# A change to a kernel

A Trainium2 kernel in Tile. Each change is traced through the code before it is run; then its result is given, and at the end why.

## The inputs

From the reference program:

~~~python
D_MODEL = 1024
BATCH = 1
SEQ = 512
DEPTH = 1
GRID_W = 64
CTX_LEN = 256
HEAD_DIM = 64
N_HEADS = 16
N_KV_HEADS = 4
GROUP = N_HEADS // N_KV_HEADS
ATTN_W = N_HEADS * HEAD_DIM
KV_W = N_KV_HEADS * HEAD_DIM
WINDOW = 128
ATTN_BLOCK = 128
ATTN_SCALE = HEAD_DIM ** -0.5
ROPE_BASE = 10000.0
ROPE_PAIRS = HEAD_DIM // 4
POOL_WINDOWS = (2, 4, 8, 16)
N_POOL_GROUPS = len(POOL_WINDOWS)
POOL_W = D_MODEL
POOL_GROUP_W = POOL_W // N_POOL_GROUPS
IN_W = ATTN_W + 2 * KV_W + POOL_W + 2 * D_MODEL
SPLIT_POINTS = (ATTN_W, ATTN_W + KV_W, ATTN_W + 2 * KV_W,
                ATTN_W + 2 * KV_W + POOL_W, ATTN_W + 2 * KV_W + POOL_W + D_MODEL)
N_EXPERTS = 32
TOP_K = 4
D_FF = D_MODEL
SWIGLU_ALPHA = 1.702
SWIGLU_LIMIT = 7.0
EXPERT_BLOCK = 128
NORM_EPS = 1e-5
NEG_INF = -1e30
kernel_name = 'hybrid_dit_gqa_pool_moe_block'
_drawn_inputs = setup_inputs
def setup_inputs(seed: int = 0) -> dict:
    key = jax.random.key(seed)
    ks = jax.random.split(key, 24)
    def nrm(k, shape, scale):
        return jax.random.normal(k, shape, jnp.float32) * scale
    D = D_MODEL
    return {
        'x': nrm(ks[0], (BATCH, SEQ, D), 1.0),
        'c': nrm(ks[1], (BATCH, D), 1.0),
        'ctx': nrm(ks[2], (BATCH, CTX_LEN, D), 1.0),
        'c_ctx': nrm(ks[3], (D,), 1.0),
        'w_ada': nrm(ks[4], (DEPTH, D, 6 * D), 0.5 * D ** -0.5),
        'b_ada': nrm(ks[5], (DEPTH, 6 * D), 0.02),
        'norm1_g': 1.0 + nrm(ks[6], (DEPTH, D), 0.02),
        'norm2_g': 1.0 + nrm(ks[7], (DEPTH, D), 0.02),
        'w_in': nrm(ks[8], (DEPTH, D, IN_W), D ** -0.5),
        'b_in': nrm(ks[9], (DEPTH, IN_W), 0.02),
        'attn_sink': nrm(ks[10], (DEPTH, N_HEADS), 0.5),
        'w_pool': nrm(ks[11], (DEPTH, N_POOL_GROUPS, POOL_GROUP_W, POOL_GROUP_W), POOL_GROUP_W ** -0.5),
        'pool_scale': 1.0 + nrm(ks[12], (DEPTH, POOL_W), 0.02),
        'w_attn_br': nrm(ks[13], (DEPTH, ATTN_W, D), ATTN_W ** -0.5),
        'w_pool_br': nrm(ks[14], (DEPTH, POOL_W, D), POOL_W ** -0.5),
        'w_out': nrm(ks[15], (DEPTH, D, D), D ** -0.5),
        'w_router': nrm(ks[16], (DEPTH, D, N_EXPERTS), D ** -0.5),
        'b_router': nrm(ks[17], (DEPTH, N_EXPERTS), 0.01),
        'w_gu': nrm(ks[18], (DEPTH, N_EXPERTS, D, 2 * D_FF), D ** -0.5),
        'b_gu': nrm(ks[19], (DEPTH, N_EXPERTS, 2 * D_FF), 0.02),
        'w_down': nrm(ks[20], (DEPTH, N_EXPERTS, D_FF, D), D_FF ** -0.5),
        'b_down': nrm(ks[21], (DEPTH, N_EXPERTS, D), 0.02),
        'final_g': 1.0 + nrm(ks[22], (D,), 0.02),
    }
def setup_inputs(seed=0):
    import zlib
    import numpy as np
    out = dict(_drawn_inputs(seed))
    spreads = {}
    factors = {'ctx': 3.335,
     'norm1_g': 8.0,
     'norm2_g': 19.682,
     'b_in': 6.552,
     'attn_sink': 8.0,
     'pool_scale': 7.963,
     'b_router': 48.84,
     'b_gu': 42.091,
     'b_down': 64.0,
     'final_g': 8.326}
    for name, (base, spread) in spreads.items():
        noise = np.random.default_rng([zlib.crc32(name.encode()), seed]).standard_normal(out[name].shape)
        drawn = base * np.exp(spread * noise) if base else spread * noise
        out[name] = __import__('jax').numpy.asarray(drawn.astype(out[name].dtype))
    for name, factor in factors.items():
        out[name] = (out[name] * factor).astype(out[name].dtype)
    return out
~~~

## The kernel

This version passes the check below. Parts that the changes do not touch are left out, as marked.

~~~python
from functools import partial
from contextlib import ExitStack
import numpy as np
import concourse.bass as bass
import concourse.tile as tile
from concourse import mybir
from concourse._compat import with_exitstack
F32 = mybir.dt.float32
F32R = mybir.dt.float32r
BF = mybir.dt.bfloat16
I32 = mybir.dt.int32
U32 = mybir.dt.uint32
# ... lines 13 to 15 left out
P = 128
D = 1024
L = 512
LC = 256
KT = D // P
NT = L // P
NTC = LC // P
HD = 64
NKV = 4
# ... lines 25 to 27 left out
NE = 32
TOPK = 4
CAP = 96
NBL = -(-L // CAP) - 1
MAXB = L * TOPK // CAP
LIMIT = 7.0
ALPHA = 1.702
# ... lines 35 to 38 left out
OQ, OK, OV, OU, OGA, OGP = 0, 1024, 1280, 1536, 2560, 3584
R_C, R_CC, R_N1, R_PS, R_BIN, R_BADA, R_END = 0, 8, 16, 24, 32, 68, 108
def shape_constants():
    pos = np.arange(L)
# ... lines 43 to 54 left out
    for g, w in enumerate(POOL_W):
        lo = np.clip(pos - w // 2, 0, L)
        hi = np.clip(pos + w // 2, 0, L)
# ... lines 58 to 60 left out
def body(ctx, tc, x, c, cx, c_ctx, w_ada, b_ada, norm1_g, norm2_g, w_in, b_in, attn_sink, w_pool,
# ... lines 62 to 70 left out
    w_gu, b_gu, w_down, b_down = w_gu[0], b_gu[0], w_down[0], b_down[0]
    out = out[0]
    cp = ctx.enter_context(tc.tile_pool(name="cp", bufs=1))
    sp = ctx.enter_context(tc.tile_pool(name="sp", bufs=1))
    wk = ctx.enter_context(tc.tile_pool(name="wk", bufs=1))
    ps = ctx.enter_context(tc.tile_pool(name="ps", bufs=1, space=bass.MemoryType.PSUM))
    dp = ctx.enter_context(tc.tile_pool(name="dp", bufs=1, space=bass.MemoryType.DRAM))
    def slot(i, shape, dt, name):
        return sp.tile(shape, dt, tag=f"s{i}", name=name)
    wac = {"i": 0}
    def wa(shape, dt, name, i=None):
        if i is None:
            i = wac["i"] % 2
            wac["i"] += 1
        return wk.tile(shape, dt, tag=f"wa{i}", bufs=1, name=name)
    def wb(shape, dt, name):
        return wk.tile(shape, dt, tag="wb", bufs=5, name=name)
    def small(shape, dt, name, bufs=4):
        return wk.tile(shape, dt, tag=f"sm_{name}", bufs=bufs, name=name)
    def ps_s(name):
        return ps.tile([P, 1024], F32, tag="S", bufs=2, name=name)
# ... lines 92 to 97 left out
    def split(hi, lo, raw, eng="act"):
# ... lines 99 to 105 left out
    def mm3(o, lh, ll, rh, rl, n, last=True, first=True):
# ... lines 107 to 113 left out
    ident = cp.tile([P, P], F32, name="ident")
    dve.tensor_scalar(ident, jp, 0.0, None, op0=ALU.is_equal)
# ... lines 116 to 135 left out
        raw = slot(RD[ring["r"] % len(RD)], [P, KT, 256], F32, name)
# ... lines 137 to 139 left out
    def hw(shape, dt, name):
        return wk.tile(shape, dt, tag="hw", bufs=4, name=name)
    def halves(raw, m, eng="act"):
        hi = hw([P, KT, P], F32R, "whi")
        lo = hw([P, KT, P], F32R, "wlo")
# ... lines 145 to 160 left out
    bv = wk.tile([1, 256], F32, tag="tv", bufs=1, name="bv")
# ... lines 162 to 167 left out
        act.activation(t, pt, AF.Identity, bias=bcol(off, m), scale=1.0)
# ... lines 169 to 183 left out
    def x_load(i):
        src = x if i < 2 else cx
        r0 = i * 256 if i < 2 else 0
        nc.sync.dma_start(xt[i], src[r0:r0 + 256].rearrange("(t p) n -> p t n", p=P))
    def wada_load(j):
        for part in (1, 0):
            i = (13, 14, 15, "wa", "wa")[(2 * j + 1 - part) % 5]
            raw = wa([P, KT, 256], F32, "wada") if i == "wa" else slot(i, [P, KT, 256], F32, "wada")
            c0 = part * D + j * 256
# ... lines 193 to 203 left out
        raw = wad.pop((j, 1))
# ... lines 205 to 341 left out
    def k_mm(m):
        wh, wl = kw[m]
# ... lines 344 to 378 left out
    def ada_load(q, s_):
        c0 = 2 * D + q * 256
        raw = slot(s_, [P, KT, 256], F32, "wada2")
# ... lines 382 to 394 left out
    def ada_out(q, raw):
        part, cc = divmod(q, 4)
# ... lines 397 to 462 left out
    def b_out1(U):
        U["tv"] = wk.tile([64, L], F32, tag="tv", bufs=1, name="tv")
# ... lines 465 to 483 left out
    post, lazy, due, cnt = [], [], [], [0]
# ... lines 485 to 560 left out
    tiles, srcs = [], []
# ... lines 562 to 566 left out
    for g in range(NKV):
        if g + 1 < NKV:
            c0 = OQ + (g + 1) * 256
            add_pair(w_in[:, c0:c0 + 256], [q_epi(g + 1, m) for m in range(2)])
        for _ in range(2):
            c0 = (OGA, OGP)[gi // KT] + (gi % KT) * P
# ... lines 573 to 578 left out
    def s_split(i, part):
# ... lines 580 to 585 left out
        hi, lo = wsp[i]
        src = raws[r][:, k, m * P:(m + 1) * P]
        act.copy(hi[:, k], src)
        def f():
            pool.tensor_sub(lo[:, k], src, hi[:, k].bitcast(F32))
            if part == 1 and m == 1:
                s_load(r + 2)
            wdone[i] = wdone.get(i, 0) + 1
        f()
    def stream():
        for i, (r, m, epi) in enumerate(tiles):
            while wdone.get(i, 0) < 2:
                run_lazy(1)
            hi, lo = wsp.pop(i)
            pt = ps_b("PJ", "fps")
            n = 0
            for k in range(KT):
                for a, b in ((hi, hxa(0)), (lo, hxa(0)), (hi, hxa(1))):
# ... lines 604 to 623 left out
    at = [None] * NKV
    with tc.manual_schedule():
# ... lines 626 to 638 left out
        act.activation(es0, nsink[:, 0:1], AF.Exp, scale=1.0)
        kput1 = k_epi(1, *kp1)
        qp1 = q_mm(1, *wq1)
        qs_[0] = slot(18, [P, GRP, L], F32R, "qs")
# ... lines 643 to 649 left out
        due.extend((KD + i, f) for i, f in enumerate(kput1))
        st = stream()
        wtot = sum(FPW) * sum(UW.get(u, 1.0) for u in range(NU + 1))
        nmm, wsum, tot = 0, 0.0, len(tiles) * 3 * KT
        A = Bu = Bp = None
        for u in range(NU + 2):
            Bp, Bu, A = Bu, A, (unit(u) if u < NU else None)
            g, n = divmod(u, 4)
            if u < NU and n == 0:
                if g + 1 < NKV:
                    qs_[g + 1] = slot(18 + (g + 1) % 2, [P, GRP, L], F32R, "qs")
            for k in range(SL):
                run_post()
                if Bu and Bu["n"] == 0 and k == 3:
                    at[Bu["g"]] = slot(4 + Bu["g"], [P, 2, 2, L], F32R, f"at{Bu['g']}")
                if A and k < GRP:
                    A["S", k] = ps_s("S")
                    att_scores(A["S", k], qs_[g], A["g"], A["n"], k, A["lo"], A["nl"])
# ... lines 668 to 674 left out
                q = ada_at.get(u - 1)
                if k == 5 and q is not None:
# ... lines 677 to 683 left out
                if A and 1 <= k <= GRP:
                    a_exp(A, k - 1, A.pop(("S", k - 1)))
# ... lines 686 to 695 left out
                for d in [d for d in due if d[0] <= cnt[0]]:
                    lazy.append(d[1])
                    due.remove(d)
                if k == 5 and q is not None:
# ... lines 700 to 702 left out
                if k == 0 and q is not None:
                    for kk in ADN[k]:
                        ada_mul_d(araw[q], kk)
                q = ada_at.get(u)
                if k and q is not None:
                    if k == 3:
                        ada_mul_p(araw[q])
                    for kk in ADN[k]:
                        ada_mul_d(araw[q], kk)
                wsum += FPW[k] * UW.get(u, 1.0)
# ... lines 713 to 724 left out
        lazy.extend(f for _, f in due)
        run_lazy(99)
    qs = qs_[3]
    if "kk" in dbg:
        for v in range(2):
            nc.sync.dma_start(dbg["kk"][v, :, :, 0:L], kkx[v].bitcast(F32))
            nc.sync.dma_start(dbg["kk"][v, :, :, L:], kkc[:, v].bitcast(F32))
# ... lines 732 to 734 left out
    if "at" in dbg:
        for g in range(NKV):
            nc.sync.dma_start(dbg["at"][g], at[g].bitcast(F32))
        return
    def bc_row(ap1d, n):
        return bass.AP(tensor=ap1d.tensor, offset=ap1d.offset, ap=[[0, P], [1, n]])
    inv = [slot(("17a", "17b")[i], [P, 2, L], F32, "inv") for i in range(2)]
    for i in range(2):
        nc.sync.dma_start(inv[i].rearrange("p g l -> p (g l)"),
                          bass.AP(tensor=cinv_t.tensor, offset=cinv_t.offset + 2 * i * L, ap=[[0, P], [1, 2 * L]]))
    po = [None] * 4
    mix = []
    def mix_g(g, df, wph, wpl):
        pg = slot(13 + g, [P, 2, 2, L], F32R, f"po{g}")
        po[g] = pg
        for m in range(2):
            ms = slice(m * P, (m + 1) * P)
# ... lines 752 to 755 left out
            act.activation(pg[:, 0, m, :], pt, AF.Copy, bias=0.0, scale=sc)
            dve.scalar_tensor_tensor(pg[:, 1, m, :], pt, sc, pg[:, 0, m, :].bitcast(F32),
                                     op0=ALU.mult, op1=ALU.subtract)
    for g, w in list(enumerate(POOL_W))[::-1]:
        raw = load_w(w_in[:, OU + g * 256:OU + (g + 1) * 256], "wu_")
        wpr = wk.tile([P, 2, 256], F32, tag="pl", bufs=3, name="wpr")
        nc.sync.dma_start(wpr, w_pool[g].rearrange("(k p) n -> p k n", p=P))
        wph = wk.tile([P, 2, 256], F32R, tag="ph", bufs=3, name="wph")
        wpl = wk.tile([P, 2, 256], F32R, tag="pl", bufs=3, name="wpl")
        split(wph, wpl, wpr)
        df = slot(18 + g % 2, [P, 2, 2, L], F32R, "diff")
        for m in range(2):
            wh, wl = halves(raw, m)
            pt = ps_any("ups")
            mm3(pt, wh, wl, hxa(0), hxa(1), KT)
            buf = wa([P, 3, L + 2 * PAD], F32, "ubuf")
# ... lines 772 to 774 left out
            act.activation(up[:, PAD:PAD + L], pt, AF.Identity, bias=bcol(OU, 2 * g + m), scale=1.0)
# ... lines 776 to 788 left out
        if mix:
            mix.pop()()
# ... lines 791 to 793 left out
    rowb = [wa([P, 2, D], F32, f"rowb{i}") for i in range(2)]
    g1b, s2b, t2b = rowb[0][:, 0], rowb[0][:, 1], rowb[1][:, 0]
    mg0 = [slot(("17a", "17b")[v], [P, 2, L], F32R, f"mg0{v}") for v in range(2)]
    mg = [slot(18 + i, [P, 2, 2, L], F32R, f"mg{i}") for i in range(2)]
    mgx = [[wk.tile([P, L], F32R, tag=("ph", "pl")[v], bufs=3, name="mgx") for m in range(2)]
# ... lines 799 to 803 left out
    ga_t = [slot(i, [P, 4, L], F32, f"gatedA{i}") for i in range(2)]
    def br_load(c8):
        wbr, cc = (w_attn_br, w_pool_br)[c8 // 4], c8 % 4
        return load_w(wbr[:, cc * 256:(cc + 1) * 256], "wbr_")
    def br_gate(mm):
        sg_ = wb([P, L], F32, "sg")
# ... lines 810 to 818 left out
    def wo_load(i):
        src = w_out[:, i * 256:(i + 1) * 256]
        if i > 1:
            return load_w(src, "wo")
        raw = slot(2 + i, [P, KT, 256], F32, "wo")
        nc.sync.dma_start(raw, src.rearrange("(k p) n -> p k n", p=P))
        return raw
    def wo_split(i, j):
        if j == 0:
            wsh[i] = slot((4, 6, 2, 0)[i], [P, KT, 256], F32R, f"woh{i}")
            ws[i] = slot((5, 7, 3, 1)[i], [P, KT, 256], F32R, f"wol{i}")
        k = slice(4 * j, 4 * j + 4)
        split(wsh[i][:, k], ws[i][:, k], wor[i][:, k])
    raw, braw, sgs = None, br_load(0), br_gate(0)
    adas = {NADA: ada_load(NADA, 2), NADA + 1: ada_load(NADA + 1, 3)}
    for dst, part in ((g1b, 2), (t2b, 3)):
        nc.sync.dma_start(dst, bc_row(adad[part - 2], D))
    for i in range(2 * KT):
# ... lines 837 to 843 left out
        act.activation(sg_, sg_, AF.Sigmoid)
        wh, wl = halves(raw, i % 2)
        pt = ps_any("brps")
        src = at if i < KT else po
        mm3(pt, wh, wl, hsel(src, 0), hsel(src, 1), KT)
        (fin_a if i < KT else fin_p)(i % KT, pt, sg_)
        if i == 1:
            mix.pop()()
        if i == 4:
            nc.sync.dma_start(s2b, bc_row(adad[2], D))
# ... lines 854 to 863 left out
        if q < 16:
# ... lines 865 to 867 left out
            else:
                ada_out(q, adas.pop(q))
# ... lines 870 to 880 left out
    h2d = dp.tile([L, D], F32, name="h2d")
    acc = dp.tile([L, D], F32, name="acc")
    for j in range(2):
        wo_split(3, j)
    n2row = hw([P, D], F32, "n2row")
# ... lines 886 to 889 left out
    dve.tensor_scalar(s2b, s2b, 1.0, None, op0=ALU.add)
    nc.sync.dma_start(n2row, bc_row(norm2_g[0], D))
    dve.tensor_mul(s2b, s2b, n2row)
    iota32 = cp.tile([P, NE], F32, name="iota32")
    pool.iota(iota32, pattern=[[1, NE]], base=0, channel_multiplier=0, allow_small_or_imprecise_dtypes=True)
    iota128 = cp.tile([P, P], F32, name="iota128")
    pool.iota(iota128, pattern=[[1, P]], base=1, channel_multiplier=0, allow_small_or_imprecise_dtypes=True)
    pcol = cp.tile([NE, 1], F32, name="pcol")
    pool.iota(pcol, pattern=[[0, 1]], base=0, channel_multiplier=1, allow_small_or_imprecise_dtypes=True)
    tokc = cp.tile([P, NT], F32, name="tokc")
    pool.iota(tokc, pattern=[[P, NT]], base=-int(BIG), channel_multiplier=1,
# ... lines 901 to 907 left out
    Mb = cp.tile([P, NT, NE], BF, name="Mb")
    G = cp.tile([P, NT, NE], F32, name="G")
    rank1 = cp.tile([P, NT, NE], F32, name="rank1")
    ss4 = cp.tile([P, NT, 4], F32, name="ss4")
    ss2 = cp.tile([P, NT], F32, name="ss2")
    rs2 = cp.tile([P, NT], F32, name="rs2")
    X1, H2, TK = [None] * NT, [None] * NT, [None] * NT
    ht = slot(16, [P, 2, KT, P], F32, "h2T")
    def w_load(t):
        xh = slot(13 + t % 3, [P, 2, D], F32, "xh")
        X1[t], H2[t] = xh[:, 0], xh[:, 1]
        nc.sync.dma_start(X1[t], x[t * P:(t + 1) * P])
    def n2_s(t, i):
        cs = slice(i * 256, (i + 1) * 256)
        dve.tensor_mul(H2[t][:, cs], X1[t][:, cs], s2b[:, cs])
    def w_out_q(t, i, late=False):
        ts, cs = slice(t * P, (t + 1) * P), slice(i * 256, (i + 1) * 256)
# ... lines 925 to 930 left out
        jk = wb([P, 256], F32, "jk")
# ... lines 932 to 937 left out
    def n2_h(t):
        h2 = H2[t]
        for i in range(2):
            cs = slice(i * L, (i + 1) * L)
            dve.scalar_tensor_tensor(h2[:, cs], h2[:, cs], rs2[:, t:t + 1], t2b[:, cs], op0=ALU.mult,
                                     op1=ALU.add)
# ... lines 944 to 947 left out
    def h2tr(t):
        h2, hv = H2[t], ht[:, t % 2]
        for i in range(2):
            pt = ps_s("h2ps")[:, 0:L]
            for k in range(4):
                pe.transpose(pt[:, k * P:(k + 1) * P], h2[:, (4 * i + k) * P:(4 * i + k + 1) * P], ident)
            act.copy(hv[:, 4 * i:4 * i + 4, :].rearrange("p k t -> p (k t)"), pt)
    def lgt(t):
# ... lines 956 to 959 left out
        lt_ = wk.tile([NE, P], F32, tag="ot", bufs=1, name="lgT")
        act.activation(lt_, pl_[0:NE, 0:P], AF.Identity, bias=br, scale=1.0)
        TK[t] = pl_, lt_
    def lgt_t(t):
        pl_, lt_ = TK[t]
        pe.transpose(pl_[:, P:P + NE], lt_, ident[0:NE, 0:NE])
# ... lines 966 to 969 left out
    def topk(*ts):
# ... lines 971 to 973 left out
        for k, t in enumerate(ts):
# ... lines 975 to 977 left out
        dve.tensor_scalar(nv, v8[:, :, 0], -1.0, None, op0=ALU.mult)
        ex = small([P, 2, TOPK], F32, "ex", 2)[:, 0:n]
        sm = small([P, 2], F32, "sm", 2)[:, 0:n]
        for k in range(n):
            act.activation(ex[:, k], v8[:, k, 0:TOPK], AF.Exp, bias=nv[:, k:k + 1], scale=1.0,
                           accum_out=sm[:, k:k + 1])
        oh4 = wb([P, 2, TOPK, NE], F32, "oh4")[:, 0:n]
        for k in range(n):
            dve.tensor_tensor(oh4[:, k], iota32[:, None, :].to_broadcast([P, TOPK, NE]),
                              i8[:, k, 0:TOPK, None].to_broadcast([P, TOPK, NE]), op=ALU.is_equal)
# ... lines 988 to 991 left out
    def tab_rank(t, eng):
        oh4 = TK[t][5][:, 0]
        bt = tab["b", t] = wb([P, TOPK, 3, NE], F32R, "tabB")
        dve.tensor_scalar(bt[:, :, 0, :], oh4, tokc[:, t:t + 1], None, op0=ALU.mult)
        rj = small([P, TOPK], F32, "rj", 2)
        tmp = wb([P, TOPK, NE], F32, "tabR")
        dve.tensor_mul(tmp, oh4, rank1[:, t, None, :].to_broadcast([P, TOPK, NE]))
        dve.reduce_sum(rj, tmp, axis=AX.X)
        at_ = tab["a", t] = wb([P, TOPK, CAP], F32R, "tabA")
        for j in range(TOPK):
            eng.tensor_scalar(at_[:, j, :], iota128[:, 0:CAP], rj[:, j:j + 1], None, op0=ALU.is_equal)
    def gates(t):
        a, b, n, sm, ex, oh4 = TK[t]
        dve.reciprocal(sm, sm)
        dve.tensor_mul(ex, ex, sm[:, :, None].to_broadcast([P, n, TOPK]))
        dve.tensor_mul(oh4, oh4, ex[:, :, :, None].to_broadcast([P, n, TOPK, NE]))
# ... lines 1008 to 1013 left out
    def tab_mm(t):
# ... lines 1015 to 1017 left out
        for j in range(TOPK):
            pe.matmul(tab["ps"][0:CAP, 0:3 * NE], tab["a", t][:, j, :],
                      tab["b", t][:, j].rearrange("p c e -> p (c e)"),
                      start=t == 0 and j == 0, stop=t == NT - 1 and j == TOPK - 1)
    def tab_out():
        o = tab["ps"][0:CAP, 0:3 * NE].rearrange("p (c e) -> p c e", c=3)
        dve.tensor_scalar(igs[0:CAP], o[:, 0, :], BIG, None, op0=ALU.add)
    def tab_gt():
        o = tab["ps"][0:CAP, 0:3 * NE].rearrange("p (c e) -> p c e", c=3)
        dve.reduce_sum(gts[0:CAP], o[:, 1:3, :].rearrange("p c e -> p e c"), axis=AX.X)
        dve.tensor_scalar(ltok[0:CAP], o[:, 0, NE - 1:NE], BIG, None, op0=ALU.add)
    def rnk(t):
        pr = ps_any("rkps")
        for tt in range(t):
# ... lines 1032 to 1055 stand in the diff
    g2r = hw([P, D], F32, "g2r")
    nc.sync.dma_start(g2r, bc_row(adad[3], D))
    ltok = cp.tile([P, 1], F32, name="ltok")
    def gather(ig):
        xg = xgb[mr["x"] % 2][0:CAP]
        mr["x"] += 1
        pool.indirect_dma_start(out=xg, out_offset=None, in_=h2d,
                                in_offset=bass.IndirectOffsetOnAxis(ap=ig, axis=0),
                                bounds_check=L - 1, oob_is_err=False)
        return xg
    def dyn_gather(dr, dc):
        oh = wk.tile([P, NT, CAP], F32R, tag="ph", bufs=3, name="oh")
        for t in range(NT):
            pool.tensor_scalar(oh[:, t, :], iota128[:, 0:CAP], dr[:, t:t + 1], None, op0=ALU.is_equal)
        sl = ps_b("PT", "slps")
        for t in range(NT):
            pe.matmul(sl[0:CAP, 0:4], oh[:, t, :], dc[:, t, :], start=t == 0, stop=t == NT - 1)
        ig = small([P, 1], I32, "ig")[0:CAP]
        dve.tensor_scalar(ig, sl[0:CAP, 0:1], BIG, None, op0=ALU.add)
        gt = small([P, 1], F32, "gt")[0:CAP]
        dve.reduce_sum(gt, sl[0:CAP, 2:4], axis=AX.X)
        return gather(ig), ig, gt
    def trans_split(src, hi, lo):
        pt = ps_b("PT", "trps")
        for k in range(4):
            pe.transpose(pt[:, k * CAP:(k + 1) * CAP], src[:, k * P:(k + 1) * P], ident[0:CAP, 0:CAP])
        split(hi, lo, pt[:, 0:4 * CAP].rearrange("p (k s) -> p k s", k=4))
    def prep_x(xg, i, xT):
        ks = slice(4 * i, 4 * i + 4)
# ... lines 1085 to 1099 stand in the diff
                                compute_op=ALU.add)
    bdn = []
    idt = cp.tile([P, NT], I32, name="idt")
    pool.iota(idt, pattern=[[P, NT]], base=0, channel_multiplier=1)
    abt = {}
    def f_gT():
        for i in range(2):
            bdn.append(wk.tile([NE, L], F32, tag="pl", bufs=3, name="bdn"))
            nc.sync.dma_start(bdn[i], b_down[:, i * L:(i + 1) * L])
        abt["gT"] = wk.tile([NE, L], F32, tag="pl", bufs=3, name="gT")
        pt = ps_b("PT", "gTps")
        for t in range(NT):
            pe.transpose(pt[0:NE, t * P:(t + 1) * P], G[:, t, :], ident)
        act.copy(abt["gT"], pt[0:NE, :])
    def f_abm(t, i):
        pt = ps_b("PT", "abps")
        pe.matmul(pt, abt["gT"][:, t * P:(t + 1) * P], bdn[i], start=True, stop=True)
        abt["ps"] = pt
    def f_abv(t, i):
        if i == 0:
            abt["y"] = hw([P, D], F32, "y")
# ... lines 1121 to 1180 stand in the diff
        cs = slice(n * L, (n + 1) * L)
        dve.scalar_tensor_tensor(st["y"][:, cs], st["dn"][n], st["gt"], g2r[0:CAP, cs], op0=ALU.mult,
                                 op1=ALU.mult)
        if st is ST[-1]:
            act.copy(fin["y"][0:CAP, 0, cs], st["y"][:, cs])
            if n == 0:
                fin_lo(st, 0)
        elif n == 1:
# ... lines 1189 to 1200 stand in the diff
    def fin_lo(st, n):
        cs = slice(n * L, (n + 1) * L)
        dve.tensor_sub(fin["y"][0:CAP, 1, cs], st["y"][:, cs], fin["y"][0:CAP, 0, cs].bitcast(F32))
    def fin_add(i, t):
        cs = slice(i * L, (i + 1) * L)
        pt = ps_s("fin")[:, 0:L] if t % 2 else ps_b("PT", "fin")
        xt_ = fin["x"][t]
        for v in range(2):
            pe.matmul(pt, fin["o"][0:CAP, t * P:(t + 1) * P], fin["y"][0:CAP, v, cs], start=v == 0, stop=v == 1)
        dve.tensor_add(xt_[:, 0, cs], xt_[:, 0, cs], pt)
        act.activation(fin["j"][:, cs], xt_[:, 0, cs], AF.Square, accum_out=ss3[:, t, i:i + 1])
        if t == 3:
            pool.tensor_mul(xt_[:, 1, cs], xt_[:, 0, cs], fin["g"][:, cs])
    def fin_out():
        xs, ssum = fin["x"], small([P, NT], F32, "fsum", 2)
        dve.reduce_sum(ssum, ss3, axis=AX.X)
        rsqrt(rs3, ssum, NT, "fin")
        for t in (0, 3, 1, 2):
            if t == 3:
                act.activation(xs[t][:, 1], xs[t][:, 1], AF.Copy, scale=rs3[:, t:t + 1])
            else:
                dve.scalar_tensor_tensor(xs[t][:, 1], xs[t][:, 0], rs3[:, t:t + 1], fin["g"], op0=ALU.mult,
                                         op1=ALU.mult)
            nc.sync.dma_start(out[t * P:(t + 1) * P], xs[t][:, 1])
    def fin_rest(first):
        for t in range(2):
            fin_add(0, t)
        if first:
            fin_lo(ST[-1], 1)
# ... lines 1230 to 1234 left out
    ss3 = cp.tile([P, NT, 2], F32, name="ss3")
    rs3 = cp.tile([P, NT], F32, name="rs3")
    def fin_oh():
        it = wk.tile([P, L], F32, tag="pl", bufs=3, name="iota512")
        pool.iota(it, pattern=[[1, L]], base=0, channel_multiplier=0, allow_small_or_imprecise_dtypes=True)
        fin["o"] = wk.tile([P, L], F32R, tag="pl", bufs=3, name="ohT")
        dve.tensor_scalar(fin["o"][0:CAP], it[0:CAP], ltok[0:CAP], None, op0=ALU.is_equal)
    def f_gather(e):
        st = ST[e]
        st["iscat"], st["gt"] = igs[0:CAP, e:e + 1], gts[0:CAP, e:e + 1]
        st["xg"] = gather(st["iscat"])
    def f_x(st, i):
        if i == 0:
            st["xT"] = new_xT()
        prep_x(st["xg"], i, st["xT"])
# ... lines 1250 to 1252 left out
    def f_cm():
        lt["p"] = ps_b("PT", "cnt")
        for t in range(NT):
            pe.matmul(lt["p"][0:NE, 0:1], Mb[:, t, :], onesb[:, 0:1], start=t == 0, stop=t == NT - 1)
    def f_cv():
        lw = lt["lw"] = wk.tile([NE, P], F32, tag="ot", bufs=1, name="lw")
        cnt, nb, fl = lw[:, 0:1], lw[:, 1:2], lw[:, 3:3 + NBL]
        dve.tensor_copy(cnt, lt["p"][0:NE, 0:1])
        dve.tensor_scalar(fl, iota32[0:NE, 1:NBL + 1], float(CAP), None, op0=ALU.mult)
# ... lines 1262 to 1265 left out
    def f_sm():
# ... lines 1267 to 1269 left out
    def f_sv():
# ... lines 1271 to 1275 left out
        dve.tensor_scalar(d_, iota32[0:NE, 0:MAXB], stt, None, op0=ALU.subtract)
        dve.tensor_scalar(oh_, d_, nb, None, op0=ALU.is_lt)
        dve.scalar_tensor_tensor(oh_, d_, 0.0, oh_, op0=ALU.is_ge, op1=ALU.mult)
        dve.tensor_scalar(lw[:, 64:64 + MAXB], oh_, pcol, None, op0=ALU.mult)
        dve.tensor_scalar(d_, d_, 1.0, float(CAP), op0=ALU.add, op1=ALU.mult)
        dve.tensor_mul(lw[:, 64 + MAXB:64 + 2 * MAXB], d_, oh_)
    def f_lm():
        lt["p"] = ps_b("PT", "lst2")
        pe.matmul(lt["p"][:, 0:2 * MAXB], onesf[0:NE, :], lt["lw"][:, 64:64 + 2 * MAXB], start=True, stop=True)
    def f_lv():
        dve.tensor_copy(lst.rearrange("p a b -> p (a b)"), lt["p"][:, 0:2 * MAXB])
# ... lines 1287 to 1361 stand in the diff
        for t in range(3):
            w_load(t)
        for c in range(2):
            do_load(c)
        for q, (t, i) in enumerate(units):
            w_out_q(t, i, q >= 14)
            if q in (3, 7):
                n2_r(t)
                n2_h(t)
                acc_out(t)
                h2_out(t)
# ... lines 1373 to 1380 left out
            if q == 9:
                h2tr(1)
                do_load(2)
                do_load(3)
# ... lines 1385 to 1389 left out
            if q == 11:
                lgt(1)
                do_load(4)
                do_hi(0)
                do_lo(0, pool)
# ... lines 1395 to 1403 left out
            if q == 14:
                n2_h(2)
                do_load(5)
                do_load(6)
# ... lines 1408 to 1416 left out
        do_load(7)
        do_load(8)
        do_hi(1)
        do_lo(1, pool)
# ... lines 1421 to 1439 left out
        f_gather(0)
        f_gather(1)
        do_load(9)
        acc_out(3)
        bg_hi()
        tab_gt()
        do_lo(2)
        gates_g(2)
        gates_g(3)
        for i in range(2):
# ... lines 1450 to 1478 stand in the diff
            nc.sync.dma_start(brow, b_gu[bass.ds(e, 1), :])
            dr = wb([P, NT], F32, "dr")
            thr = wb([P, 1], F32, "thr")
            dve.tensor_copy(thr, lst[:, 1, bass.ds(it, 1)])
            dve.tensor_copy(dr, rank1.rearrange("p t e -> p e t")[:, bass.ds(e, 1), :])
            dve.tensor_scalar(dr, dr, thr, None, op0=ALU.subtract)
            dg = wb([P, NT], F32, "dg")
            dve.tensor_copy(dg, G.rearrange("p t e -> p e t")[:, bass.ds(e, 1), :])
            dc = wb([P, NT, 4], F32R, "dc")
            dve.tensor_copy(dc[:, :, 0], tokc)
            dve.tensor_scalar(dc[:, :, 1], tokc, 0.0, None, op0=ALU.mult)
            dve.tensor_copy(dc[:, :, 2], dg)
            dve.tensor_sub(dc[:, :, 3], dg, dc[:, :, 2].bitcast(F32))
            def dbias(o, c0):
                pe.matmul(o, ones1[:, 0:CAP], brow[:, c0:c0 + L], start=False, stop=True)
            xg, iscat, gt = dyn_gather(dr, dc)
            xT = new_xT()
# ... lines 1496 to 1509 stand in the diff
        'w_pool', 'pool_scale', 'w_attn_br', 'w_pool_br', 'w_out', 'w_router', 'b_router', 'w_gu', 'b_gu',
        'w_down', 'b_down', 'final_g']
_OUTS = [((1, L, D), 'float32')]
def kernel(**inputs):
    import concourse.bacc as bacc
    from concourse.bass_utils import run_bass_kernel_spmd
    nc = bacc.Bacc("TRN2", target_bir_lowering=False, num_devices=1)
    arrays, args = {}, []
    named = [(n, np.ascontiguousarray(inputs[n])) for n in _INS]
    named += list(zip(('rope', 'cinv'), shape_constants()))
    for name, a in named:
        arrays[f"in_{name}_dram"] = a
        args.append(nc.dram_tensor(f"in_{name}_dram", a.shape, mybir.dt.from_np(a.dtype),
                                   kind="ExternalInput").ap())
    for i, (shape, dtype) in enumerate(_OUTS):
        dt = mybir.dt.from_np(np.dtype(dtype))
        args.append(nc.dram_tensor(f"out_{i}_dram", shape, dt, kind="ExternalOutput").ap())
# ... lines 1527 to 1530 left out
~~~

## The check

Each version is built for the chip and then run in the instruction-level simulator with its race detector on. The run must end, and the outputs must be finite and agree with the reference within bounds. A version can fail by a data race, a semaphore race, a deadlock, NaN or inf, wrong values, a read of memory that it has not written, or a refusal by the build. The simulator fills memory that was never written with NaN and refuses most reads of bytes that still belong to an earlier tile. Tile gives a tile its slot at its first write; tiles of one tag take their slots in the order in which the code first writes them, while other ready work may be reordered; a deadlock over slots is found when the kernel is built.

## Change 1, to the kernel above

~~~diff
--- before.py
+++ after.py
@@ -1032,24 +1032,26 @@
             pe.matmul(pr[:, 0:NE], onesb, Mb[:, tt, :], start=tt == 0, stop=False)
         pe.matmul(pr[:, 0:NE], lstr, Mb[:, t, :], start=t == 0, stop=True)
         dve.scalar_tensor_tensor(rank1[:, t, :], pr[:, 0:NE], 1.0, Mb[:, t, :], op0=ALU.add, op1=ALU.mult)
-    RS, HS, LS = (9, "wa1", 4, 10, 5, 6, 3, 2), (7, 0, 1, 18), (14, 19, 16, 13)
-    R0 = (9, 10, 4, 5, 6, 3, 2)
-    mr = {"r": 0, "h": 0, "x": 0}
+    RS, HS, LS = (9, 10, 4, 5, 6, 3, 2, "wa1"), (7, 0, 1, 18), (14, 19, 16)
+    mr = {"r": 0, "h": 0, "l": 0, "x": 0}
     def mload(src):
-        r = mr["r"]
-        i = R0[r] if r < len(R0) else RS[(r - len(R0)) % len(RS)]
-        raw = wa([P, 4, L], F32, "mw", 1) if i == "wa1" else slot(i, [P, 4, L], F32, "mw")
+        i = RS[mr["r"] % len(RS)]
         mr["r"] += 1
+        raw = wa([P, 2, D], F32, "mw", 1) if i == "wa1" else slot(i, [P, 2, D], F32, "mw")
         nc.sync.dma_start(raw, src)
         return raw
+    def hi_tile():
+        mr["h"] += 1
+        return slot(HS[(mr["h"] - 1) % len(HS)], [P, 2, D], F32R, "mwh")
+    def lo_tile():
+        mr["l"] += 1
+        return slot(LS[(mr["l"] - 1) % len(LS)], [P, 2, D], F32R, "mwl")
     def msplit(raw):
-        hi = slot(HS[mr["h"] % len(HS)], [P, 4, L], F32R, "mwh")
-        lo = slot(LS[mr["h"] % len(LS)], [P, 4, L], F32R, "mwl")
-        mr["h"] += 1
+        hi, lo = hi_tile(), lo_tile()
         split(hi, lo, raw)
         return hi, lo
-    selm = cp.tile([2 * NE, NE], F32R, name="selm")
-    dve.tensor_add(selm, ident[0:2 * NE, 0:NE], ident[0:2 * NE, NE:2 * NE])
+    selm = cp.tile([P, NE], F32R, name="selm")
+    dve.tensor_add(selm, ident[:, 0:NE], ident[:, NE:2 * NE])
     xgb = [hw([P, D], F32, f"xgb{i}") for i in range(2)]
     for i in range(2):
         pool.memset(xgb[i][0:CAP], 0.0)
@@ -1085,15 +1087,17 @@
         trans_split(xg[:, i * L:(i + 1) * L], xT[:, 0, ks, :], xT[:, 1, ks, :])
     def new_xT():
         return wa([P, 2, KT, CAP], F32R, "xT", 0)
-    def new_aT(j):
-        return slot(("17a", "17b")[j], [P, 2, 4, CAP], F32R, f"aT{j}")
-    def mm_chunk(o, lhs, kh, w, first, last):
+    def mm_chunk(os_, lhs, w, first, last, by_half=False):
         wh, wl = w
-        for k in range(4):
-            kk = 4 * kh + k
-            for a, b in ((0, wh), (1, wh), (0, wl)):
-                pe.matmul(o, lhs(a, kk), b[:, k, :], start=first and k == 0 and a == 0 and b is wh,
-                          stop=last and k == 3 and b is wl)
+        seq = [(k, a, b, j) for a, b in ((0, wh), (1, wh), (0, wl)) for k in range(2) for j in range(2)]
+        if by_half:
+            seq = sorted(seq, key=lambda x: x[3])
+        seen, left = set(), [x[3] for x in seq]
+        for k, a, b, j in seq:
+            left.remove(j)
+            pe.matmul(os_[j], lhs(a, k), b[:, k, j * L:(j + 1) * L], start=first and j not in seen,
+                      stop=last and j not in left)
+            seen.add(j)
     def scatter(y, iscat):
         pool.indirect_dma_start(out=acc, out_offset=bass.IndirectOffsetOnAxis(ap=iscat, axis=0),
                                 in_=y, in_offset=None, bounds_check=L - 1, oob_is_err=False,
@@ -1121,60 +1125,64 @@
         dve.tensor_mul(abt["y"][:, i * L:(i + 1) * L], abt["ps"], g2r[:, i * L:(i + 1) * L])
         if i:
             scatter(abt["y"], idt[:, t:t + 1])
-    def chunk_src(e, kind, j, kh):
-        if kind == "d":
-            src, c0 = w_down, j * L
-        else:
-            src, c0 = w_gu, (D if kind == "l" else 0) + j * L
-        rows = slice(kh * 512, (kh + 1) * 512)
+    def chunk_src(e, kind, kk):
+        src, c0 = (w_down, 0) if kind == "d" else (w_gu, D if kind == "l" else 0)
+        rows = slice(kk * 256, (kk + 1) * 256)
         if isinstance(e, int):
-            return src[e, rows, c0:c0 + L].rearrange("(k p) n -> p k n", p=P)
-        return src[bass.ds(e, 1), rows, c0:c0 + L].rearrange("o (k p) n -> p (o k) n", p=P)
+            return src[e, rows, c0:c0 + D].rearrange("(k p) n -> p k n", p=P)
+        return src[bass.ds(e, 1), rows, c0:c0 + D].rearrange("o (k p) n -> p (o k) n", p=P)
     bg = {}
     def bg_load():
-        bg["r"] = slot(18, [2 * NE, 2 * D], F32, "bgr")
+        bg["r"] = slot(18, [P, 2 * D], F32, "bgr")
+        pool.memset(bg["r"][2 * NE:], 0.0)
         for i in range(2):
             nc.sync.dma_start(bg["r"][i * NE:(i + 1) * NE, :], b_gu)
     def bg_hi():
-        bg["h"] = slot(15, [2 * NE, 2 * D], F32R, "bgh")
+        bg["h"] = slot(15, [P, 2 * D], F32R, "bgh")
         act.copy(bg["h"], bg["r"])
     def bg_lo():
         hl = slice(NE, 2 * NE)
         dve.tensor_sub(bg["h"][hl], bg["r"][hl], bg["h"][hl].bitcast(F32))
     def sbias(e):
         def f(o, c0):
-            pe.matmul(o, selm[:, e:e + 1].to_broadcast([2 * NE, CAP]), bg["h"][:, c0:c0 + L], start=False,
+            pe.matmul(o, selm[:, e:e + 1].to_broadcast([P, CAP]), bg["h"][:, c0:c0 + L], start=False,
                       stop=True)
         return f
-    def chunk_mm(st, kind, j, kh, w):
+    def chunk_mm(st, kind, kk, w):
+        first, last = kk == 0, kk == 3
         if kind == "d":
-            if kh == 0 and j == 0:
+            if first:
                 st["dn"] = [ps_b(("PV", "PJ")[q], "dn")[0:CAP] for q in range(2)]
-            mm_chunk(st["dn"][j], lambda a, kk: st["aT"][kh][:, a, kk - 4 * kh, :], kh, w, kh == 0, kh == 1)
+            mm_chunk(st["dn"], lambda a, k: st["aT"][kk // 2][:, a, kk % 2 * 2 + k, :], w, first, last,
+                     last and st is ST[-1])
             return
-        if kh == 0:
-            st[kind] = ps_s("gu")[0:CAP, 0:L]
-        mm_chunk(st[kind], lambda a, kk: st["xT"][:, a, kk, :], kh, w, kh == 0, False)
-        if kh == 1:
-            st["bias"](st[kind], (D if kind == "l" else 0) + j * L)
+        if first:
+            st[kind] = ps_s("gu")[0:CAP, :]
+        halves_ = [st[kind][:, j * L:(j + 1) * L] for j in range(2)]
+        mm_chunk(halves_, lambda a, k: st["xT"][:, a, 2 * kk + k, :], w, first, False)
+        if last:
+            for j in range(2):
+                st["bias"](halves_[j], (D if kind == "l" else 0) + j * L)
     def f_gm(st):
-        st["gm"] = wb([P, L], F32, "gm")[0:CAP]
+        gs = slot(13, [P, 2, D], F32, "gs")
+        st["gm"], st["sl"] = gs[0:CAP, 0], gs[0:CAP, 1]
         dve.tensor_scalar(st["gm"], st["g"], LIMIT, None, op0=ALU.min)
     def f_sgm(st):
-        st["sgm"] = wb([P, L], F32, "sgm")[0:CAP]
-        act.activation(st["sgm"], st["gm"], AF.Sigmoid, scale=ALPHA)
+        act.activation(st["sl"], st["gm"], AF.Sigmoid, scale=ALPHA)
     def f_gs(st):
-        dve.tensor_mul(st["gm"], st["gm"], st["sgm"])
+        dve.tensor_mul(st["gm"], st["gm"], st["sl"])
     def f_av(st):
-        ln = wb([P, L], F32, "ln")[0:CAP]
-        dve.tensor_scalar(ln, st["l"], LIMIT, -LIMIT, op0=ALU.min, op1=ALU.max)
-        st["av"] = wk.tile([P, L], F32, tag="tv", bufs=1, name="av")[0:CAP]
-        dve.scalar_tensor_tensor(st["av"], ln, 1.0, st["gm"], op0=ALU.add, op1=ALU.mult)
+        dve.tensor_scalar(st["sl"], st["l"], LIMIT, -LIMIT, op0=ALU.min, op1=ALU.max)
+        dve.scalar_tensor_tensor(st["gm"], st["sl"], 1.0, st["gm"], op0=ALU.add, op1=ALU.mult)
     def f_aT(st, j):
         if j == 0:
-            st["aT"] = [None, None]
-        st["aT"][j] = new_aT(j)
-        trans_split(st["av"], st["aT"][j][:, 0], st["aT"][j][:, 1])
+            if st is ST[-1]:
+                both = wa([P, 2, 2, 4, CAP], F32R, "aTe", 0)
+                st["aT"] = [both[:, 0], both[:, 1]]
+            else:
+                st["aT"] = [slot(i, [P, 2, 4, CAP], F32R, "aT") for i in ("17a", "17b")]
+        t = st["aT"][j]
+        trans_split(st["gm"][:, j * L:(j + 1) * L], t[:, 0], t[:, 1])
     def f_y(st, n):
         if n == 0:
             st["y"] = hw([P, D], F32, "y")[0:CAP]
@@ -1189,12 +1197,14 @@
             scatter(st["y"], st["iscat"])
     fin = {}
     def fin_load():
-        fin["y"] = slot(3, [P, 2, D], F32R, "yhl")
-        fin["g"] = slot(2, [P, D], F32, "fgr")
+        s_ = [RS[i % len(RS)] for i in range(nch - len(RS), nch)]
+        fin["free"] = s_[6:]
+        fin["y"] = slot(13, [P, 2, D], F32R, "yhl")
+        gj = slot(s_[3], [P, 2, D], F32, "fgj")
+        fin["g"], fin["j"] = gj[:, 0], gj[:, 1]
         nc.sync.dma_start(fin["g"], bc_row(final_g, D))
-        fin["j"] = slot(7, [P, D], F32, "fjk")
-        fin["x"] = [slot((4, 10, 5, 6)[t], [P, 2, D], F32, "fx") for t in range(NT)]
-        fx_load()
+        fin["x"] = [wa([P, 2, D], F32, "fx", 1) if i == "wa1" else slot(i, [P, 2, D], F32, "fx")
+                    for i in (s_[0], s_[1], s_[2], s_[4])]
     def fx_load():
         for t in range(NT):
             nc.sync.dma_start(fin["x"][t][:, 0], acc[t * P:(t + 1) * P])
@@ -1287,75 +1297,61 @@
         dve.tensor_copy(lsti[:, 0:MAXB], lt["p"][0:1, 0:MAXB])
     def f_regs():
         lt["n"] = nc.values_load(lsti[0:1, MAXB:MAXB + 1], min_val=0, max_val=MAXB)
-    GU = [(kind, j, kh) for j in range(2) for kind in "gl" for kh in range(2)]
-    DN = [("d", n, kh) for kh in range(2) for n in range(2)]
     ST = [dict(bias=sbias(e)) for e in range(NE)]
     chunks = []
-    for e in range(NE + 1):
-        if e < NE:
-            chunks += [(e,) + s_ for s_ in GU[0:2]]
-        if e > 0:
-            chunks += [(e - 1,) + s_ for s_ in DN[2:4]]
-        if e < NE:
-            chunks += [(e,) + s_ for s_ in GU[2:8] + DN[0:2]]
+    for e in range(NE):
+        chunks += [(e, kind, kk) for kind in "gl" for kk in range(4)]
+        if e:
+            chunks += [(e - 1, "d", kk) for kk in range(4)]
+    chunks += [(NE - 1, "d", kk) for kk in range(4)]
+    idx = {c: i for i, c in enumerate(chunks)}
+    nch = len(chunks)
     raws, spl = {}, {}
     def do_load(c):
-        if c < len(chunks):
+        if c < nch:
             raws[c] = mload(chunk_src(*chunks[c]))
     def do_hi(c):
-        if c < len(chunks):
+        if c < nch:
             raw = raws.pop(c)
-            hi = slot(HS[mr["h"] % len(HS)], [P, 4, L], F32R, "mwh")
-            lo = slot(LS[mr["h"] % len(LS)], [P, 4, L], F32R, "mwl")
-            mr["h"] += 1
+            hi = hi_tile()
             act.copy(hi, raw)
-            spl[c] = (hi, lo, raw)
+            spl[c] = (hi, raw)
     def do_lo(c, eng=dve):
-        if c < len(chunks):
-            hi, lo, raw = spl[c]
+        if c < nch:
+            hi, raw = spl[c]
+            lo = lo_tile()
             eng.tensor_sub(lo, raw, hi.bitcast(F32))
+            spl[c] = (hi, lo)
     RGE = 12
-    PLO = (381,)
     due = {}
-    early = (f_gm, f_abv, f_cv, f_sv, f_lv)
     def at(c, fn, *a):
         due.setdefault(c, []).append((fn, a))
-    base = 0
     for e in range(NE):
-        st, n = ST[e], base
-        w = 2 if e else 0
-        pos = lambda s_: n + s_ - (0 if s_ < 2 else 2 - w)
-        nx = pos(12)
-        at(pos(2 if e else 4), f_gm, st), at(pos(2 if e else 4), f_sgm, st), at(pos(3 if e else 5), f_gs, st)
-        last = e == NE - 1
-        at(pos(6), f_av, st)
-        if not last:
-            at(pos(8), f_aT, st, 0)
-        at(pos(8), f_gm, st), at(pos(8), f_sgm, st), at(pos(9), f_gs, st)
-        if last:
-            at(pos(8), f_aT, st, 0)
-        at(pos(10), f_av, st)
-        at(pos(11) if last else nx, f_aT, st, 1)
-        at(nx + (1 if last else 3), f_y, st, 0), at(nx + (2 if last else 4), f_y, st, 1)
-        if not last:
-            at(pos(10), f_x, ST[e + 1], 0), at(pos(11), f_x, ST[e + 1], 1)
+        st = ST[e]
+        g, l, d = (idx[e, kind, 0] for kind in "gld")
+        at(g + 4, f_gm, st), at(g + 4, f_sgm, st), at(g + 5, f_gs, st)
+        at(l + 4, f_av, st)
+        t0 = idx[e + 1, "g", 0] if e + 1 < NE else l + 4
+        at(t0 + 1, f_aT, st, 0), at(t0 + 2, f_aT, st, 1)
+        at(d + 4, f_y, st, 0), at(d + 4, f_y, st, 1)
+        if e + 1 < NE:
+            x0 = idx[e - 1, "d", 0] if e else l + 4
+            at(x0 + (1 if e else 0), f_x, ST[e + 1], 0), at(x0 + (2 if e else 0), f_x, ST[e + 1], 1)
+        if e + 2 < NE:
+            at(g + 3, f_gather, e + 2)
         if e == 1:
-            at(pos(5), f_gT)
+            at(g + 1, f_gT)
         if 2 <= e < 2 + NT:
-            at(pos(5), f_abm, e - 2, 0), at(pos(7), f_abv, e - 2, 0)
-            at(pos(9), f_abm, e - 2, 1), at(pos(10), f_abv, e - 2, 1)
+            at(g + 1, f_abm, e - 2, 0), at(g + 3, f_abv, e - 2, 0)
+            at(l + 1, f_abm, e - 2, 1), at(l + 3, f_abv, e - 2, 1)
         if e == 8:
-            at(pos(5), f_cm), at(pos(7), f_cv), at(pos(9), f_sm), at(pos(10), f_sv)
+            at(g + 1, f_cm), at(g + 3, f_cv), at(l + 1, f_sm), at(l + 3, f_sv)
         if e == 9:
-            at(pos(5), f_lm), at(pos(7), f_lv)
+            at(g + 1, f_lm), at(g + 3, f_lv)
         if e == RGE:
-            at(pos(5), f_regs)
-        if e + 2 < NE:
-            at(pos(7), f_gather, e + 2)
-        if last:
-            at(nx, fin_oh), at(nx, fin_load)
-        base = nx
-    LR, LS_ = len(RS), len(HS) - 1
+            at(g + 1, f_regs)
+    at(nch - 6, fin_oh), at(nch - 5, fin_load), at(nch - 2, fx_load)
+    LS_ = len(HS) - 1
     with tc.manual_schedule():
         units = [(t, i) for t in range(2) for i in range(4)] + [(t, i) for i in range(2) for t in (2, 3)]
         units += [(t, i) for t in (2, 3) for i in (2, 3)]
@@ -1450,29 +1446,18 @@
             f_x(ST[0], i)
         bg_lo()
         do_load(10)
-        nc_ = len(chunks)
-        los = {c: [c + LS_] for c in range(nc_)}
-        los[nc_ - 5], los[nc_ - 4], los[nc_ - 3] = [], [nc_ - 2], [nc_ - 1]
-        for c in range(nc_ + 1):
+        for c in range(nch + 1):
             do_hi(c + LS_)
-            fs = due.pop(c, [])
-            tail = c >= nc_ - 8
-            for fn, a in fs:
-                if fn in early or tail:
-                    fn(*a)
-            for cc in los.get(c, []):
-                do_lo(cc, pool if cc in PLO else dve)
-            do_load(c + LS_ + LR)
-            for fn, a in fs:
-                if fn not in early and not tail:
-                    fn(*a)
-            if c < len(chunks):
-                e, kind, j, kh = chunks[c]
-                chunk_mm(ST[e], kind, j, kh, spl.pop(c)[0:2])
+            for fn, a in due.pop(c, []):
+                fn(*a)
+            if c < nch:
+                e, kind, kk = chunks[c]
+                chunk_mm(ST[e], kind, kk, spl.pop(c))
+            do_lo(c + LS_)
+            do_load(c + LS_ + len(RS))
         fin_rest(True)
-        HS, LS, RS = (0, 1), LS[0:2], (9, 13)
+        HS, LS, RS = (0, 1), (14, 19), fin["free"]
         mr["r"] = 0
-        R0 = ()
         with tc.For_i(0, lt["n"], 1) as it:
             e = nc.values_load(lsti[0:1, bass.ds(it, 1)], min_val=0, max_val=NE - 1)
             brow = slot(15, [1, 2 * D], F32, "brow")
@@ -1496,14 +1481,18 @@
             for i in range(2):
                 prep_x(xg, i, xT)
             st = dict(xT=xT, iscat=iscat, gt=gt, bias=dbias)
-            for kind, j, kh in GU + DN:
-                chunk_mm(st, kind, j, kh, msplit(mload(chunk_src(e, kind, j, kh))))
-                if kind == "g" and kh == 1:
+            for kind in "gld":
+                for kk in range(4):
+                    chunk_mm(st, kind, kk, msplit(mload(chunk_src(e, kind, kk))))
+                if kind == "g":
                     f_gm(st), f_sgm(st), f_gs(st)
-                if kind == "l" and kh == 1:
-                    f_av(st), f_aT(st, j)
-                if kind == "d" and kh == 1:
-                    f_y(st, j)
+                for j in range(2):
+                    if kind == "l":
+                        if j == 0:
+                            f_av(st)
+                        f_aT(st, j)
+                    if kind == "d":
+                        f_y(st, j)
             fx_load()
             fin_rest(False)
 _INS = ['x', 'c', 'ctx', 'c_ctx', 'w_ada', 'b_ada', 'norm1_g', 'norm2_g', 'w_in', 'b_in', 'attn_sink',
~~~

### Trace

1. The diff, hunk by hunk.
 - Hunk 1: `RS` becomes one ring of eight raws, `HS` has four tags, and `LS` loses 13. Raws become [P, 2, D]. `selm` grows to P rows.
 - Hunk 2: `new_aT` goes. `mm_chunk` now drives two output halves.
 - Hunk 3: chunks are 256 rows by 1024 columns. `bgr` and `bgh` have P rows with a memset. `g` and `l` take a whole `S` tile. `gs` is a new tile in `s13`. The last expert's aT moves to `wa0`.
 - Hunk 4: `fin_load` puts `yhl` in `s13`, takes its other tags from `s_`, and sets `fin["free"]`.
 - Hunk 5: new chunk order and new `due` positions.
 - Hunk 6: simpler main loop. In the dynamic loop, `LS` is (14, 19) and `RS` is `fin["free"]`.
 - Hunk 7: the dynamic body runs by kind and calls the new `f_gm`.

2. Startup raws. Loads 0 to 6 take 9, 10, 4, 5, 6, 3, 2, as `R0` gave. Load 7 now takes `wa1` and load 8 takes 9, where it was 9 and then `wa1`. The two calls are adjacent, so the swap moves nothing across other code. Load 9 takes 10, and raw 1 was read by `do_lo(1, pool)` before it. Load 10 takes 4, and raw 2 was read by `do_lo(2)` before it. This closes.

3. Main rings, with `LS_` = 3.
 - c = 0: `do_hi(3)` writes tag 18, after `bg_lo` has read `bgr`. `chunk_mm` then reads hi 0 and lo 0. `do_lo(3)` writes tag 14, which lo 0 held. `do_load(11)` takes RS[3] = 5, raw 3, just read.
 - c = 100: hi 103 takes HS[3], last held by chunk 99. lo 103 takes LS[1], held by chunk 100, whose matmuls precede it. Load 111 takes RS[7], held by raw 103.
 - c = 383: the three calls are cut by `c < nch`.
 Each earlier reader stands before the new writer, so the rings close.

4. Chunk numbers. There are 32 × 12 = 384. e=0 has g at 0 and l at 4. e=1 has g 8, l 12 and d0 at 16. e=31 has g 368, l 372, d30 376 and d31 380. `nch` is 384.

5. `mm_chunk`. Each half is 512 fp32, one 2 KiB bank, and the Trainium skill's PSUM page limits one matmul output to a bank. `start` is true once per half on kk = 0, so no second first matmul clears an open sum. Row 256·kk + 128·k is xT index 2kk + k, and aT index (kk // 2, kk % 2 · 2 + k). Values agree. `S` has two buffers: g1 at c = 8 reuses g0's, read by `f_gm` at 4; l1 at 12 reuses l0's, read by `f_av` at 8. This closes.

6. Bias operands. `bgr` rows 0 to 63 come from two DMAs, rows 64 to 127 from `pool.memset(bg["r"][2 * NE:], 0.0)`. `bg_hi` copies all rows. `selm` is zero below row 64, because `ident` columns 0 to 63 are zero there. The sum is finite and unchanged.

7. `PT` tenancy. For e=2, `f_abm` is at 21, `f_aT(ST[1], 1)` at 22 and `f_abv` at 23. Does the transpose at 22 need the bank that `abt["ps"]` still holds? With one `PT` buffer it would; with two it would not. The definition of `ps_b` is left out, so this stays open and carries no weight.

8. Other interleaving. `y` in `hw`: f_y(ST[0]) at 20, `abt["y"]` at 23 to 27, f_y(ST[1]) at 32, with no overlap. xT(e+1) is written at l+5 and l+6, after the last l matmul at l+3. For e=0 both parts run at 8, before chunk 8's matmul. The last expert's aTe is written in `wa0` at 377, after xT's last read at 375. These close.

9. `gs` within the static part. For e, it is written at g+4 and last read by `f_aT` at t0+2, while the next `gs` is written at t0+4. For e=31, `f_aT` stands at 377 and 378. `fin_load` at 379 allocates `yhl` with tag `s13`, and its first write is `f_y` at 384. So up to the end of the static loop the order in `s13` is gs(31), then yhl, and it closes.

10. `fin_load` tags. `range(376, 384)` gives s_ = 9, 10, 4, 5, 6, 3, 2, wa1. `fin["g"]` and `fin["j"]` share 5, raw 379, whose lo was made at c = 376. x tiles take 9, 10, 4, 6; the latest, raw 380, was read at 377, and `fx_load` is at 382. Free are 2 and `wa1`, whose last raws are read at 379 and 380. This closes.

11. Dynamic loop, tag by tag. It uses 0 and 1 for hi, 14 and 19 for lo, 2 and `wa1` for raws, 15 for `brow`, 17a and 17b for aT, `wa0` for xT. In addition `f_gm(st)` calls `slot(13, [P, 2, D], F32, "gs")`. Is `yhl` finished by then? `fin_rest(True)` stands before the loop, but the loop ends with `fx_load()` and `fin_rest(False)`. `fin_rest` runs `fin_add(0, t)` for t = 0, 1 with no test of `first`, and `fin_add` has `pe.matmul(pt, fin["o"][0:CAP, ...], fin["y"][0:CAP, v, cs], ...)`. So `yhl` is read at the end of the body, after `gs` has been written in the same body. The last expert is not scattered (`if st is ST[-1]` takes the other branch), so this read is needed.

12. Tag `s13` comes from pool `sp` with `bufs=1`, and `slot` passes no other count. The first write of `gs`, the `dve.tensor_scalar` of `f_gm`, needs the slot, so `yhl` must be released. That release waits for every accessor, including the loop's `fin_add` matmuls.

13. Could those matmuls move ahead of `gs`? `fin_add(0, 0)` has t % 2 = 0 and takes `ps_b("PT", "fin")`. Tiles of `PT` are first written in code order, and `f_aT` in the same body makes `PT` tiles whose transposes read `st["gm"]`, which is `gs`. The chain is: gs write waits for yhl's release; that waits for the fin matmul; its `PT` tile follows the trps tiles; their transposes wait for gs. The circle closes whatever the `PT` count is. Before the change, `yhl` sat in tag 3, which the loop never took, and `gm` came from `wb`.

14. Weighing. The rings, PSUM halves, bias rows and tail tags hold. Step 7 is possible, and if it failed it would also be a slot deadlock. The `s13` circle of steps 11 to 13 is certain from printed lines, and is met when the kernel is built, before any value or race can be seen. The forecast is a deadlock over the slot shared by `gs` and `yhl`.

Verdict before the run: it deadlocks (chance of passing: 4 in 100).

### Result

The version deadlocked.

~~~text
DeadlockException: Deadlock detected!
Tile gs_14697 (needed by I-14698, InstTensorScalarPtr from kernel.py::1169) is waiting for a slot of tag 's13' of pool 'sp' (bufs=1); all of that tag's slots are held by yhl_14398.
Tile mw_14738 (needed by I-14739, InstDMACopy from kernel.py::1041) is waiting for a slot of tag 's2' of pool 'sp' (bufs=1); all of that tag's slots are held by mw_14701.
If the tiles on a line above must be live at the same time, raise bufs= for their tag or give some of them another tag.
  line 1516, in kernel: with tile.TileContext(nc) as tc:
~~~

## Trying a fix

Steps 11 to 13 found this: `gs_14697` waits for tag 's13' (bufs=1), held by `yhl_14398`, which the loop's `fin_add` still reads. The `mw_14738` line is likely a stall behind it. The repair can give `yhl` a tag the loop never takes; `s_[5]`, tag 3, is unassigned.

~~~diff
--- before.py
+++ after.py
@@ -1200,5 +1200,5 @@
         s_ = [RS[i % len(RS)] for i in range(nch - len(RS), nch)]
         fin["free"] = s_[6:]
-        fin["y"] = slot(13, [P, 2, D], F32R, "yhl")
+        fin["y"] = slot(s_[5], [P, 2, D], F32R, "yhl")
         gj = slot(s_[3], [P, 2, D], F32, "fgj")
         fin["g"], fin["j"] = gj[:, 0], gj[:, 1]
~~~

Raw 381 is the last weight tile in tag 3; its low half is made at c = 378, before `fin_load` at 379 and the first write of `yhl` at 384. The loop takes 2 and `wa1` for raws, so `gs` has 13 alone. The tile size matches the raws, so no space is added. The remaining risk is a loop fault hidden until now, such as another held slot or a wrong value; the printed tags show none. Chance of passing: 87 in 100.

The patched version passed the check.

The pass confirms that with `yhl` in `s_[5]`, tag 3, the build orders the loop and the outputs agree; it was not run on a chip. The patch cures the fault for the check, adds no wait inside the loop and gives up no part of the change. Tag 7 would likely serve too: chunk 380 is the last to use it, and the loop takes only 0 and 1 for high halves. That was not run.

## Why change 1 failed

In an SBUF pool with `bufs=1`, where no other count is passed for the tag, a tile that the body of a dynamic loop (`tc.For_i`) writes cannot share a tag with a tile written before the loop and read anywhere in that body, since every further round reads the earlier tile again. The rule comes from the check's slot rules and the code. Before the change `yhl` sat in tag 3, which the loop did not take, and `gm` came from `wb` with `bufs=5`, so the two never met.

On a chip. The build stops while the instructions are being ordered, so no program exists and nothing reaches a chip.

The trace in hindsight. The forecast was right, and steps 11 and 12 decided it: the late read of `yhl` in the loop body and the one slot of `s13` both hold.

Step 7 rested on the left-out `ps_b`. The patched version keeps those lines and passes, so that doubt is settled for the check.

Step 13's `PT` chain also leans on code order around the unprinted `ps_b`. The printed `S` tag (`bufs=2`) closes the circle without it: the matmul of `fin_add(0, 1)` takes the third `S` tile of the body, while `g` is read by the waiting `f_gm` and `l` by `f_av`, which comes after it.

To carry over. When a change gives a tile inside a loop a tag from a `bufs=1` pool, look for a tile of that tag written before the loop and still read anywhere in the loop body, here at its end through `fin_rest(False)`.
